# A change to a kernel

A Trainium2 kernel in Tile for eight cores. Each change is traced through the code before it is run; then its result is given, and at the end why.

## The inputs

From the reference program:

~~~python
D_MODEL = 1024
BATCH = 1
SEQ = 256
DEPTH = 1
ATTN_GROUPS = ((128, 1), (512, 4), (2048, 16))
N_ATTN_GROUPS = len(ATTN_GROUPS)
ATTN_HEADS = 8
ATTN_HEAD_DIM = D_MODEL // 16
ATTN_GROUP_WIDTH = ATTN_HEADS * ATTN_HEAD_DIM
ATTN_QKV_WIDTH = N_ATTN_GROUPS * ATTN_GROUP_WIDTH
RET_HEADS = 4
RET_KEY_DIM = D_MODEL // 8
RET_VALUE_DIM = 2 * RET_KEY_DIM
RET_QK_WIDTH = RET_HEADS * RET_KEY_DIM
RET_V_WIDTH = RET_HEADS * RET_VALUE_DIM
RET_CHUNK = 128
N_BRANCHES = 2
IN_SPLITS = (ATTN_QKV_WIDTH, ATTN_QKV_WIDTH, ATTN_QKV_WIDTH,
             RET_QK_WIDTH, RET_QK_WIDTH, RET_V_WIDTH, RET_V_WIDTH,
             D_MODEL, D_MODEL)
IN_WIDTH = sum(IN_SPLITS)
N_EXPERT_GROUPS = 4
EXPERTS_PER_GROUP = 8
N_EXPERTS = N_EXPERT_GROUPS * EXPERTS_PER_GROUP
TOP_K_IN_GROUP = 2
EXPERT_FF = D_MODEL // 2
EPS = 1e-6
kernel_name = "hybrid_dilated_attn_retention_hmoe_block"
_drawn_inputs = setup_float32
def setup_float32(seed: int = 0) -> dict:
    key = jax.random.key(0)
    ks = jax.random.split(key, 16)
    f32 = jnp.float32
    nrm = lambda k, shape, fan_in: jax.random.normal(k, shape, f32) * (fan_in ** -0.5)
    gain = lambda k, shape: 1.0 + 0.01 * jax.random.normal(k, shape, f32)
    return {
        "x": jax.random.normal(ks[0], (BATCH, SEQ, D_MODEL), f32),
        "g_mix": gain(ks[1], (DEPTH, D_MODEL)),
        "w_in": nrm(ks[2], (DEPTH, D_MODEL, IN_WIDTH), D_MODEL),
        "w_attn_branch": nrm(ks[3], (DEPTH, ATTN_GROUP_WIDTH, D_MODEL), ATTN_GROUP_WIDTH),
        "w_ret_branch": nrm(ks[4], (DEPTH, RET_V_WIDTH, D_MODEL), RET_V_WIDTH),
        "w_out": nrm(ks[5], (DEPTH, D_MODEL, D_MODEL), D_MODEL),
        "g_ffn": gain(ks[6], (DEPTH, D_MODEL)),
        "w_group_router": nrm(ks[7], (DEPTH, D_MODEL, N_EXPERT_GROUPS), D_MODEL),
        "b_group_router": 0.01 * jax.random.normal(ks[8], (DEPTH, N_EXPERT_GROUPS), f32),
        "w_expert_router": nrm(ks[9], (DEPTH, D_MODEL, N_EXPERTS), D_MODEL),
        "b_expert_router": 0.01 * jax.random.normal(ks[10], (DEPTH, N_EXPERTS), f32),
        "w_gate": nrm(ks[11], (DEPTH, N_EXPERTS, D_MODEL, EXPERT_FF), D_MODEL),
        "w_up": nrm(ks[12], (DEPTH, N_EXPERTS, D_MODEL, EXPERT_FF), D_MODEL),
        "w_down": nrm(ks[13], (DEPTH, N_EXPERTS, EXPERT_FF, D_MODEL), EXPERT_FF),
        "g_final": gain(ks[14], (D_MODEL,)),
    }
def setup_float32(seed=0):
    import zlib
    import numpy as np
    out = dict(_drawn_inputs(seed))
    spreads = {}
    factors = {'b_group_router': 3.907, 'b_expert_router': 8.0, 'g_final': 33.124, 'g_ffn': 3.133}
    for name, (base, spread) in spreads.items():
        noise = np.random.default_rng([zlib.crc32(name.encode()), seed]).standard_normal(out[name].shape)
        drawn = base * np.exp(spread * noise) if base else spread * noise
        out[name] = __import__('jax').numpy.asarray(drawn.astype(out[name].dtype))
    for name, factor in factors.items():
        out[name] = (out[name] * factor).astype(out[name].dtype)
    return out
def setup_inputs():
    return {k: jnp.asarray(v).astype(jnp.bfloat16) for k, v in setup_float32(0).items()}
~~~

## The kernel

This version passes the check below.

~~~python
from contextlib import ExitStack
import numpy as np
from concourse import mybir
import concourse.bass as bass
BF = mybir.dt.bfloat16
F32 = mybir.dt.float32
RG = [list(range(8))]
ALU = mybir.AluOpType
ACT = mybir.ActivationFunctionType
AX = mybir.AxisListType.X
SH = ("core_a", "core_b", "hbm")
EPS = 1e-6
LOAD_AHEAD_US = 2.3
def input_shard_spec():
    return {
        "w_attn_branch": (None, None, SH),
        "w_ret_branch": (None, None, SH),
        "w_out": (None, None, SH),
        "w_gate": (None, SH, None, None),
        "w_up": (None, SH, None, None),
        "w_down": (None, SH, None, None),
    }
def _per_core():
    t = np.zeros((8, 128, 4), np.float32)
    for c in range(8):
        t[c] = (0.125 if c < 3 else 1.0, -(2.0 ** -(c + 1)), np.log1p(-(2.0 ** (-5.0 - c // 2))), -0.5 * np.log(128.0))
    return t
def kernel(tc, ins, outs):
    nc = tc.nc
    out = outs[0]
    pc_d = nc.inline_tensor(_per_core(), name="per_core")
    I32 = mybir.dt.int32
    ps_mm = nc.tensor.matmul
    V, A, PE, GP = nc.vector, nc.scalar, nc.tensor, nc.gpsimd
    with tc.sbuf_pool(name="sb", bufs=1) as sb, tc.psum_pool(name="ps", bufs=1) as psp, ExitStack() as es:
        def b1(shape, dt=F32):
            return psp.tile(shape, dt, name="b1", tag="b1", bufs=4)
        def b2(shape, dt=F32):
            return psp.tile(shape, dt, name="b2", tag="b2", bufs=2)
        def T(shape, dt, name, tag=None):
            return sb.tile(shape, dt, name=name, tag=tag or name)
        def dep(i, on):
            tc.add_manual_dep(i.ins, on.ins.name, mybir.DependencyInfo(mybir.DependencyClass.Sync, mybir.DependencyReason.DATA), reason="dma order")
        x = T([128, 2, 1024], BF, "x")
        nc.sync.dma_start(out=x[:, 0], in_=ins["x"][0, 0:128, :])
        A.dma_start(out=x[:, 1], in_=ins["x"][0, 128:256, :])
        gv = T([8, 128], BF, "gv")
        nc.sync.dma_start(out=gv[:], in_=ins["g_mix"][0].rearrange("(k p) -> k p", p=128))
        WG = T([128, 4, 8, 512], BF, "WG")
        WU = T([128, 4, 8, 512], BF, "WU")
        WD = T([128, 4, 4, 1024], BF, "WD")
        chunks = []
        for W, nm in ((WG, "w_gate"), (WU, "w_up")):
            for h in range(4):
                for e in range(4):
                    src = ins[nm][0, e].rearrange("(k p) c -> p k c", p=128)
                    chunks.append((W[:, e, h * 2:(h + 1) * 2], src[:, h * 2:(h + 1) * 2]))
        for q in range(4):
            for e in range(4):
                chunks.append((WD[:, e, :, q * 256:(q + 1) * 256], ins["w_down"][0, e, :, q * 256:(q + 1) * 256].rearrange("(k p) c -> p k c", p=128)))
        dst, src = chunks.pop()
        chunks += [(dst[:, 2 * h:2 * h + 2], src[:, 2 * h:2 * h + 2]) for h in range(2)]
        for n in range(2):
            nc.sync.dma_start(out=chunks[n][0], in_=chunks[n][1])
        pid = nc.sync.partition_id()
        win = ins["w_in"][0].rearrange("(k p) c -> p k c", p=128)
        wt = T([128, 8, 512], BF, "wt")
        wv = T([128, 8, 320], BF, "wv")
        wrq = T([128, 8, 128], BF, "wrq")
        wrk = T([128, 8, 128], BF, "wrk")
        wgr = T([128, 8, 128], BF, "wgr")
        wga = T([128, 8, 128], BF, "wga")
        wgb = T([128, 8, 128], BF, "wgb")
        chain = []
        def big(dst, src, us):
            i = nc.sync.dma_start(out=dst, in_=src)
            ahead = 0.0
            for j, d in reversed(chain):
                if ahead >= LOAD_AHEAD_US:
                    dep(i, j)
                    break
                ahead += d
            chain.append((i, us))
        small = []
        def ld(dst, off, n=64):
            if small:
                o, i = small.pop(0)
                nc.sync.dma_start(out=o, in_=i)
            big(dst, win[:, :, bass.ds(off, n)], n / 88 if n < 256 else n / 163)
        hd = pid * 64
        rh = (pid // 2) * 128
        pc = T([128, 4], F32, "pc")
        nc.sync.dma_start(out=pc[:], in_=pc_d[bass.ds(pid, 1), :, :].rearrange("o p c -> p (o c)"))
        for h in range(2):
            big(wt[:, 4 * h:4 * h + 4], win[:, 4 * h:4 * h + 4, bass.ds(pid * 512, 512)], 1.57)
        gr8 = T([8, 128], BF, "gr8")
        nc.sync.dma_start(out=gr8[:], in_=ins["g_final"][:].rearrange("(q f) -> q f", q=8))
        row = T([1, 141], BF, "row")
        other = (pid // 2) * 8 + ((pid + 1) % 2) * 4
        bgr, ber = ins["b_group_router"], ins["b_expert_router"]
        small += [(row[:, 0:128], ins["g_ffn"][0:1, bass.ds(pid * 128, 128)]), (row[:, 128:132], bgr[:, :]), (row[:, 132:133], bgr[:, bass.ds(pid // 2, 1)]),
                 (row[:, 133:137], ber[:, bass.ds(pid * 4, 4)]), (row[:, 137:141], ber[:, bass.ds(other, 4)])]
        gcol = T([128, 1], BF, "gcol")
        wgo = T([128, 4], BF, "wgo")
        weo = T([128, 32], BF, "weo")
        small += [(gcol[:], ins["g_ffn"][0, bass.ds(pid * 128, 128)].rearrange("(p o) -> p o", o=1)),
                  (wgo[:], ins["w_group_router"][0, bass.ds(pid * 128, 128), :]), (weo[:], ins["w_expert_router"][0, bass.ds(pid * 128, 128), :])]
        ld(wrq[:], rh + 4608, 128)
        ld(wrk[:], rh + 5120, 128)
        ld(wv[:, :, 64:320], rh * 2 + 5632, 256)
        ld(wv[:, :, 0:64], hd + 4096)
        ld(wgr[:], pid * 128 + 6656, 128)
        ld(wga[:], pid * 128 + 7680, 128)
        ld(wgb[:], pid * 128 + 8704, 128)
        wa = T([128, 4, 128], BF, "wa")
        big(wa[:], ins["w_attn_branch"][0].rearrange("(p t) n -> p t n", t=4), 0.36)
        wrb = T([128, 8, 128], BF, "wrb")
        big(wrb[:], ins["w_ret_branch"][0].rearrange("(p t) n -> p t n", t=8), 0.79)
        for o, n in small:
            nc.sync.dma_start(out=o, in_=n)
        wo = T([128, 8, 128], BF, "wo")
        big(wo[:], ins["w_out"][0].rearrange("(p t) n -> p t n", t=8), 0.79)
        for n, (dst, src) in enumerate(chunks[2:]):
            big(dst, src, 0.79 if n < 36 else 0.05)
        es.enter_context(tc.manual_schedule(engines={mybir.EngineType.PE, mybir.EngineType.Activation, mybir.EngineType.DVE}))
        Di = T([128, 256], I32, "Di")
        GP.iota(Di[:], pattern=[[-1, 256]], base=128, channel_multiplier=1)
        bk_i = T([8, 128], I32, "bk_i")
        iota = T([128, 32], BF, "iota")
        wz = T([128, 512], BF, "wz")
        V.memset(wz[:], 0.0)
        ones_b = T([128, 128], BF, "ones_b")
        V.memset(ones_b[:], 1.0)
        mhalf = T([128, 2], F32, "mhalf")
        GP.memset(mhalf[:], -0.5)
        GP.iota(bk_i[:], pattern=[[-1, 8], [0, 16]], base=0, channel_multiplier=1)
        GP.iota(iota[:], pattern=[[1, 32]], base=1, channel_multiplier=0, allow_small_or_imprecise_dtypes=True)
        ident = T([128, 128], BF, "ident")[:]
        tri = T([128, 128], BF, "tri")[:]
        selm = T([128, 2, 32], BF, "selm")
        blk = T([8, 128], BF, "blk")
        X16 = T([128, 256], I32, "X16")
        X4 = T([128, 256], I32, "X4")
        mbs = T([128, 768], BF, "mbs")
        dts = T([128, 256], F32, "dts")
        bia = T([128, 256], F32, "bia")
        identf = T([128, 128], F32, "identf")
        quadf = T([128, 128], F32, "quadf")
        def cmp(out, in_, v, op):
            V.tensor_scalar(out=out, in0=in_, scalar1=v, scalar2=None, op0=op)
        V.memset(selm[:], 0.0)
        cmp(ident, Di[:, 0:128], 128, ALU.is_equal)
        cmp(X16[:], Di[:], 15, ALU.bitwise_and)
        cmp(X4[:], Di[:], 3, ALU.bitwise_and)
        V.tensor_scalar(out=dts[:], in0=Di[:], scalar1=-1.0, scalar2=128.0, op0=ALU.mult, op1=ALU.add)
        cmp(blk[:], bk_i[:], 0, ALU.is_equal)
        def warm(n):
            w = b1([128, 512])
            for _ in range(n):
                ps_mm(w[:], lhsT=wz[:, 0:128], rhs=wz[:], start=True, stop=True)
        junk = T([128, 1024], BF, "junk", "ats")
        junk2 = T([128, 1024], BF, "junk2", "hT")
        ss = T([128, 2], F32, "ss")
        rstd = T([128, 2], F32, "rstd")
        def rms(ssum, r):
            n, w = r.shape
            V.tensor_scalar(out=r, in0=ssum, scalar1=EPS, scalar2=None, op0=ALU.add)
            return GP.tensor_tensor(out=r, in0=r, in1=mhalf[0:n, 0:w], op=ALU.pow)
        warm(10)
        A.activation(junk[:], x[:, 0], ACT.Square, scale=1.0 / 32, accum_out=ss[:, 0:1])
        V.scalar_tensor_tensor(out=junk2[:], in0=x[:, 1], scalar=1.0 / 1024, in1=x[:, 1], op0=ALU.mult, op1=ALU.mult, accum_out=ss[:, 1:2])
        gp = b1([128, 8], BF)
        PE.transpose(gp[:], gv[:], ident[0:8, 0:8])
        r1 = rms(ss[:], rstd[:])
        dh = T([128, 2, 128], BF, "dh")
        dlo = T([128, 2, 128], BF, "dlo")
        for b in range(2):
            V.tensor_scalar(out=dh[:, b], in0=ident, scalar1=rstd[:, b:b + 1], scalar2=None, op0=ALU.mult)
            V.scalar_tensor_tensor(out=dlo[:, b], in0=ident, scalar=rstd[:, b:b + 1], in1=dh[:, b], op0=ALU.mult, op1=ALU.subtract)
        gT = T([128, 8], F32, "gT")
        V.tensor_copy(out=gT[:], in_=gp[:])
        hT = T([128, 8, 256], BF, "hT")
        for b in range(2):
            for h in range(2):
                xp = b1([128, 4, 128])
                sl = slice(b * 128, (b + 1) * 128)
                ks = slice(4 * h, 4 * h + 4)
                for k in range(4):
                    xk = x[:, b, (4 * h + k) * 128:(4 * h + k + 1) * 128]
                    ps_mm(xp[:, k], lhsT=xk, rhs=dh[:, b], start=True, stop=False)
                    ps_mm(xp[:, k], lhsT=xk, rhs=dlo[:, b], start=False, stop=True)
                if b == 0 and h == 1:
                    for k in range(4):
                        A.activation(hT[:, 4 + k, sl], xp[:, k], ACT.Copy, scale=gT[:, 4 + k:5 + k])
                else:
                    V.tensor_tensor(out=hT[:, ks, sl], in0=xp[:], in1=gT[:, ks].unsqueeze(2).broadcast_to([128, 4, 128]), op=ALU.mult)
        vpid = nc.vector.partition_id()
        xow = T([128, 2, 128], BF, "xow")
        cmp(identf[:], Di[:, 0:128], 128, ALU.is_equal)
        cmp(quadf[:], X16[:, 0:128], 0, ALU.is_equal)
        cmp(tri, Di[:, 0:128], 128, ALU.is_le)
        for b in range(2):
            cmp(selm[:, b, 16 * b:16 * b + 16], X16[:, 0:16], 0, ALU.is_equal)
        dep(GP.affine_select(out=dts[:], in_=dts[:], pattern=[[1, 256]], compare_op=ALU.is_ge, fill=1e6, base=0, channel_multiplier=-1), r1)
        A.activation(dts[:], dts[:], ACT.Exp, scale=pc[:, 2:3], bias=pc[:, 3:4])
        dep(GP.tensor_scalar(out=bia[:], in0=Di[:], scalar1=pc[:, 1:2], scalar2=None, op0=ALU.mult), r1)
        GP.affine_select(out=bia[:], in_=bia[:], pattern=[[-1, 256]], compare_op=ALU.is_ge, fill=-1e30, base=128, channel_multiplier=1)
        GP.affine_select(out=mbs[:, 0:256], in_=bia[:], pattern=[[1, 256]], compare_op=ALU.is_ge, fill=-1e30, base=0, channel_multiplier=-1)
        for g, X in ((1, X16), (2, X4)):
            V.scalar_tensor_tensor(out=mbs[:, g * 256:(g + 1) * 256], in0=X[:], scalar=-1e30, in1=bia[:], op0=ALU.mult, op1=ALU.add)
        gfin = T([128, 128], F32, "gfin")
        gff = T([128, 141], F32, "gff")
        def projT(wt):
            p = b1([128, 256])
            for k in range(8):
                ps_mm(p[:], lhsT=wt[:, k], rhs=hT[:, k], start=k == 0, stop=k == 7)
            return p
        rq = T([128, 256], BF, "rq")
        rk = T([128, 256], BF, "rk")
        ath = T([64, 8, 256], BF, "ath")
        eva = T([128, 4, 256], BF, "eva")
        evr = T([128, 8, 256], BF, "evr")
        mgA = T([128, 8, 256], BF, "mgA")
        lgA = T([128, 8, 28], F32, "lgA")
        h2 = T([128, 8, 2, 128], BF, "h2")
        xr = T([128, 2, 128], F32, "xr")
        rsb = [T([128, 2, 256], BF, f"rsb{q}") for q in range(4)]
        fin = T([128, 2, 8, 128], BF, "fin")
        dsts = [ath, eva, evr, mgA, lgA, h2, xr] + rsb + [fin]
        cc = es.enter_context(tc.collective(replica_groups=RG, shared_outs=[t[:] for t in dsts], sems=len(dsts) + 3))
        free = list(cc.sems)
        def gather(dst, src, pat):
            r = free.pop(0)
            inc = cc.remote_dma_broadcast_einops(dst, src, remote_sem=r, **pat)
            cc.wait_inc(r, inc, acquire=[dst])
        ats = T([64, 8, 256], BF, "ats")
        for m in range(4):
            p = b1([128, 256])
            for k in range(8):
                ps_mm(p[:], lhsT=wt[:, k, m * 128:(m + 1) * 128], rhs=hT[:, k], start=k == 0, stop=k == 7)
            if m % 2 == 0:
                for h in range(2):
                    A.activation(ats[:, 2 * m + h], p[h * 64:(h + 1) * 64], ACT.Copy, scale=pc[0:64, 0:1])
            else:
                for h in range(2):
                    V.tensor_scalar(out=ats[:, 2 * m + h], in0=p[h * 64:(h + 1) * 64], scalar1=pc[0:64, 0:1], scalar2=None, op0=ALU.mult)
        gather(ath[:], ats[:], dict(rearrange="R p S f -> S p R f"))
        va = T([128, 2, 320], BF, "va")
        vb = T([128, 2, 2, 64], BF, "vb")
        def vproj(b):
            p = b1([128, 320])
            for k in range(8):
                ps_mm(p[:], lhsT=hT[:, k, b * 128:(b + 1) * 128], rhs=wv[:, k], start=k == 0, stop=k == 7)
            A.copy(out=va[:, b], in_=p[:])
        A.copy(out=rq[:], in_=projT(wrq)[:])
        V.tensor_copy(out=rk[:], in_=projT(wrk)[:])
        V.tensor_copy(out=xow[:], in_=x[:, :, bass.ds(vpid * 128, 128)])
        vproj(0)
        vproj(1)
        gb = b1([128, 288])
        ps_mm(gb[:, 0:128], lhsT=blk[:], rhs=gr8[:], start=True, stop=True)
        ps_mm(gb[:, 128:269], lhsT=ones_b[0:1, :], rhs=row[:], start=True, stop=True)
        A.copy(out=gfin[:], in_=gb[:, 0:128])
        A.copy(out=gff[:], in_=gb[:, 128:269])
        AT0 = T([128, 256], BF, "AT0")
        AT1 = T([128, 128], BF, "AT1")
        at = b1([128, 384])
        ps_mm(at[:, 0:256], lhsT=rk[:, 0:128], rhs=rq[:], start=True, stop=True)
        ps_mm(at[:, 256:384], lhsT=rk[:, 128:256], rhs=rq[:, 128:256], start=True, stop=True)
        V.tensor_tensor(out=AT0[:], in0=at[:, 0:256], in1=dts[:], op=ALU.mult)
        V.tensor_tensor(out=AT1[:], in0=at[:, 256:384], in1=dts[:, 0:128], op=ALU.mult)
        grp = b1([128, 2, 128])
        th = T([128, 2, 128], F32, "th")
        for i in range(2):
            for k in range(8):
                ps_mm(grp[:, i], lhsT=hT[:, k, i * 128:(i + 1) * 128], rhs=wgr[:, k], start=k == 0, stop=k == 7)
        A.activation(th[:], grp[:], ACT.Tanh, scale=0.5)
        y = b2([128, 2, 512])
        ps_mm(y[:, 0, 0:256], lhsT=AT0[:, 0:128], rhs=va[:, 0, 64:320], start=True, stop=True)
        ps_mm(y[:, 1, 0:256], lhsT=AT0[:, 128:256], rhs=va[:, 0, 64:320], start=True, stop=False)
        ps_mm(y[:, 1, 0:256], lhsT=AT1[:], rhs=va[:, 1, 64:320], start=False, stop=True)
        st = T([128, 2, 6], F32, "st")
        mv = T([128, 2, 2], F32, "mv")
        rs_ = T([128, 2], F32, "rs_")
        for i in range(2):
            V.bn_stats(out=st[:, i], in_=y[:, i, 0:256])
            V.bn_aggr(out=mv[:, i], in_=st[:, i])
        rms(mv[:, :, 1], rs_[:])
        oat = T([64, 256], BF, "oat")
        ort = T([128, 256], BF, "ort")
        mneg = T([128, 2], F32, "mneg")
        den = T([128, 2], F32, "den")
        rd = T([128, 2], F32, "rd")
        S = [b1([128, 3, 128]), b2([128, 3, 256])]
        for i in range(2):
            nk = 128 * (i + 1)
            for g in range(3):
                ps_mm(S[i][:, g, 0:nk], lhsT=ident, rhs=mbs[:, g * 256 + 256 - nk:(g + 1) * 256], start=g == 0 or g == 2 * i, stop=False, skip_group_check=True)
        for i in range(2):
            nk = 128 * (i + 1)
            for g in range(3):
                qq = ath[:, (0, 2, 1)[g]]
                kk = ath[:, (3, 5, 4)[g]]
                ps_mm(S[i][:, g, 0:nk], lhsT=qq[:, i * 128:(i + 1) * 128], rhs=kk[:, 0:nk], start=False, stop=True, skip_group_check=True)
        P = [T([128, 3, 128 * (i + 1)], BF, f"P{i}") for i in range(2)]
        PT = [T([128, 3 * (i + 1), 128], BF, f"PT{i}") for i in range(2)]
        def soft(i):
            nk = 128 * (i + 1)
            V.tensor_reduce(out=mneg[:, i:i + 1], in_=S[i][:, :, 0:nk], axis=mybir.AxisListType.XY, op=ALU.max, negate=True)
            A.activation(P[i][:], S[i][:, :, 0:nk], ACT.Exp, bias=mneg[:, i:i + 1], accum_out=den[:, i:i + 1])
        def scale(i):
            V.reciprocal(out=rd[:, i:i + 1], in_=den[:, i:i + 1])
            V.tensor_scalar(out=P[i][:], in0=P[i][:], scalar1=rd[:, i:i + 1], scalar2=None, op0=ALU.mult)
        def ptr(i):
            pt = b1([128, 3 * (i + 1), 128], BF)
            for j in range(3 * (i + 1)):
                PE.transpose(pt[:, j], P[i][:].rearrange("p g (n c) -> p (g n) c", c=128)[:, j], ident)
            V.tensor_copy(out=PT[i][:], in_=pt[:])
        def oval(i):
            o = b1([64, 128])
            nb = 3 * (i + 1)
            for j in range(nb):
                g, kb = (0, 2, 1)[j // (i + 1)], j % (i + 1)
                ps_mm(o[:], lhsT=va[:, kb, 0:64] if g == 2 else vb[:, kb, g], rhs=PT[i][:, j], start=j == 0, stop=j == nb - 1)
            A.copy(out=oat[:, i * 128:(i + 1) * 128], in_=o[:])
        vt = b1([128, 2, 2, 64], BF)
        for g in range(2):
            for b in range(2):
                PE.transpose(vt[:, b, g], ath[:, 6 + g, b * 128:(b + 1) * 128], ident[0:64, 0:64])
        sw = T([128, 2, 128], F32, "sw")
        yn = T([128, 2, 128], F32, "yn")
        og = T([128, 2, 128], BF, "og")
        soft(0)
        V.scalar_tensor_tensor(out=sw[:], in0=th[:], scalar=1.0, in1=grp[:], op0=ALU.add, op1=ALU.mult)
        soft(1)
        for i in range(2):
            V.tensor_scalar(out=yn[:, i], in0=y[:, i, bass.ds((vpid % 2) * 128, 128)], scalar1=mv[:, i, 0:1], scalar2=rs_[:, i:i + 1], op0=ALU.subtract, op1=ALU.mult)
        V.scalar_tensor_tensor(out=og[:], in0=yn[:], scalar=0.5, in1=sw[:], op0=ALU.mult, op1=ALU.mult)
        scale(0)
        V.tensor_copy(out=vb[:], in_=vt[:])
        otp = b1([128, 256], BF)
        for i in range(2):
            PE.transpose(otp[:, i * 128:(i + 1) * 128], og[:, i], ident)
        V.tensor_copy(out=ort[:], in_=otp[:])
        gather(evr[:], ort[:], dict(repeat="R (q t) f -> S (R q) t f", sizes=dict(t=8)))
        scale(1)
        ptr(0)
        ptr(1)
        oval(0)
        oval(1)
        gather(eva[:], oat[:], dict(repeat="R (q t) f -> S (R q) t f", sizes=dict(t=4)))
        sga = T([128, 256], F32, "sga", "X4")
        sgb = T([128, 256], F32, "sgb", "bia")
        for w, sg in ((wgb, sgb), (wga, sga)):
            A.activation(sg[:], projT(w)[:], ACT.Tanh, scale=0.5)
            V.tensor_scalar(out=sg[:], in0=sg[:], scalar1=0.5, scalar2=0.5, op0=ALU.mult, op1=ALU.add)
        gcf = T([128, 1], F32, "gcf")
        V.tensor_copy(out=gcf[:], in_=gcol[:])
        wr = T([128, 8, 13], F32, "wr")
        wr2 = wr[:].rearrange("p (j t) c -> p j t c", t=2)
        we2 = weo[:].rearrange("p (j t e) -> p j t e", t=2, e=4)
        def gmul(o, i):
            V.tensor_scalar(out=o, in0=i, scalar1=gcf[:], scalar2=None, op0=ALU.mult)
        gmul(wr[:, :, 0:4], wgo[:].unsqueeze(1).broadcast_to([128, 8, 4]))
        gmul(wr2[:, :, :, 4], wgo[:].unsqueeze(2).broadcast_to([128, 4, 2]))
        gmul(wr[:, :, 5:9], weo[:].rearrange("p (s e) -> p s e", e=4))
        for t in range(2):
            gmul(wr2[:, :, t, 9:13], we2[:, :, 1 - t])
        ones8 = T([128, 8], F32, "ones8")
        V.memset(ones8[:], 1.0)
        yx = T([128, 2, 1024], BF, "yx")
        V.memset(yx[:], 0.0)
        warm(6)
        pb = b1([128, 256])
        pa = b1([128, 256])
        for r in range(8):
            ps_mm(pb[:], lhsT=wrb[:, r], rhs=evr[:, r], start=r == 0, stop=r == 7)
        for r in range(4):
            ps_mm(pa[:], lhsT=wa[:, r], rhs=eva[:, r], start=r == 0, stop=r == 3)
        m1 = T([128, 256], F32, "m1")
        m2 = T([128, 256], F32, "m2")
        mg = T([128, 256], BF, "mg")
        V.tensor_tensor(out=m2[:], in0=sgb[:], in1=pb[:], op=ALU.mult)
        V.tensor_tensor(out=m1[:], in0=sga[:], in1=pa[:], op=ALU.mult)
        V.tensor_tensor(out=mg[:], in0=m1[:], in1=m2[:], op=ALU.add)
        gather(mgA[:], mg[:], dict(repeat="R (q t) f -> S (R q) t f", sizes=dict(t=8)))
        xt = b1([128, 256])
        xk = b1([128, 2, 128])
        for b in range(2):
            ps_mm(xt[:, b * 128:(b + 1) * 128], lhsT=xow[:, b], rhs=ident, start=b == 0, stop=False, skip_group_check=True)
        for b in range(2):
            ps_mm(xk[:, b], lhsT=ident, rhs=xow[:, b], start=b == 0, stop=False, skip_group_check=True)
        warm(10)
        for t in range(8):
            ps_mm(xt[:], lhsT=wo[:, t], rhs=mgA[:, t], start=False, stop=t == 7, skip_group_check=True)
        for b in range(2):
            for t in range(8):
                ps_mm(xk[:, b], lhsT=mgA[:, t, b * 128:(b + 1) * 128], rhs=wo[:, t], start=False, stop=t == 7, skip_group_check=True)
        x2T = T([128, 256], F32, "x2T", "wrq")
        sqT = T([128, 256], F32, "sqT", "m1")
        V.tensor_copy(out=x2T[:], in_=xt[:])
        A.activation(sqT[:], xt[:], ACT.Square, scale=1.0 / 32)
        lgp = b1([128, 8, 2, 14])
        for b in range(2):
            sl = slice(b * 128, (b + 1) * 128)
            ps_mm(lgp[:, :, b, 0:13], lhsT=x2T[:, sl], rhs=wr[:], start=True, stop=True)
        for b in range(2):
            sl = slice(b * 128, (b + 1) * 128)
            ps_mm(lgp[:, :, b, 13], lhsT=sqT[:, sl], rhs=ones8[:], start=True, stop=True)
        lgs = T([128, 8, 2, 14], F32, "lgs")
        h2o = T([128, 2, 128], BF, "h2o")
        x2e = T([128, 2, 128], F32, "x2e")
        x2k = T([128, 2, 128], F32, "x2k", "m2")
        V.tensor_copy(out=lgs[:], in_=lgp[:])
        gather(lgA[:], lgs[:].rearrange("p s b c -> p s (b c)"), dict(rearrange="R p S f -> S p R f"))
        V.tensor_tensor(out=h2o[:], in0=xk[:], in1=gff[:, 0:128].unsqueeze(1).broadcast_to([128, 2, 128]), op=ALU.mult)
        gather(h2[:].rearrange("p r b f -> p r (b f)"), h2o[:].rearrange("p b f -> p (b f)"), dict(repeat="R p f -> S p R f"))
        A.copy(out=x2e[:], in_=xk[:])
        warm(16)
        lg = T([128, 2, 14], F32, "lg")
        V.tensor_reduce(out=lg[:].rearrange("p b c -> p (b c)"), in_=lgA[:].rearrange("p r f -> p f r"), axis=AX, op=ALU.add)
        rstd2 = T([128, 2], F32, "rstd2")
        rms(lg[:, :, 13], rstd2[:])
        lo = T([128, 2, 13], F32, "lo")
        for b in range(2):
            V.scalar_tensor_tensor(out=lo[:, b], in0=lg[:, b, 0:13], scalar=rstd2[:, b:b + 1], in1=gff[:, 128:141], op0=ALU.mult, op1=ALU.add)
        gmx = T([128, 2], F32, "gmx")
        top = T([128, 2, 8], F32, "top")
        V.tensor_reduce(out=gmx[:], in_=lo[:, :, 0:4], axis=AX, op=ALU.max)
        for b in range(2):
            V.max(out=top[:, b], in_=lo[:, b, 5:13])
        on = T([128, 2], F32, "on")
        V.tensor_tensor(out=on[:], in0=lo[:, :, 4], in1=gmx[:], op=ALU.is_ge)
        sel = T([128, 2, 8], F32, "sel")
        V.tensor_tensor(out=sel[:], in0=lo[:, :, 5:13], in1=top[:, :, 1:2].broadcast_to([128, 2, 8]), op=ALU.is_ge)
        selo = T([128, 2, 4], BF, "selo")
        V.tensor_tensor(out=selo[:], in0=sel[:, :, 0:4], in1=on[:].unsqueeze(2).broadcast_to([128, 2, 4]), op=ALU.mult)
        ed = T([128, 2, 13], F32, "ed")
        V.tensor_tensor(out=ed[:, :, 0:5], in0=lo[:, :, 0:5], in1=gmx[:].unsqueeze(2).broadcast_to([128, 2, 5]), op=ALU.subtract)
        V.tensor_tensor(out=ed[:, :, 5:13], in0=lo[:, :, 5:13], in1=top[:, :, 0:1].broadcast_to([128, 2, 8]), op=ALU.subtract)
        ex = T([128, 2, 13], F32, "ex")
        A.activation(ex[:], ed[:], ACT.Exp)
        pos = b1([128, 2, 4])
        ps_mm(pos[:, 0], lhsT=tri, rhs=selo[:, 0], start=True, stop=True)
        ps_mm(pos[:, 1], lhsT=ones_b[:], rhs=selo[:, 0], start=True, stop=False)
        ps_mm(pos[:, 1], lhsT=tri, rhs=selo[:, 1], start=False, stop=True)
        posm = T([128, 2, 4], F32, "posm")
        rhl = T([128, 2, 2], BF, "rhl")
        V.tensor_copy(out=rhl[:, 0], in_=rstd2[:])
        V.tensor_tensor(out=rhl[:, 1], in0=rstd2[:], in1=rhl[:, 0], op=ALU.subtract)
        V.tensor_tensor(out=posm[:], in0=pos[:], in1=selo[:], op=ALU.mult)
        warm(4)
        disp = T([128, 2, 4, 32], BF, "disp")
        V.tensor_tensor(out=disp[:].rearrange("p b e s -> p (b e) s"), in0=iota.unsqueeze(1).broadcast_to([128, 8, 32]),
                        in1=posm[:].rearrange("p b e -> p (b e)").unsqueeze(2).broadcast_to([128, 8, 32]), op=ALU.is_equal)
        exs = T([128, 2, 8], F32, "exs")
        gs = T([128, 2], F32, "gs")
        esum = T([128, 2], F32, "esum")
        V.tensor_tensor(out=exs[:], in0=ex[:, :, 5:13], in1=sel[:], op=ALU.mult)
        V.tensor_reduce(out=gs[:], in_=ex[:, :, 0:4], axis=AX, op=ALU.add)
        V.tensor_reduce(out=esum[:], in_=exs[:], axis=AX, op=ALU.add)
        V.tensor_tensor(out=esum[:], in0=esum[:], in1=gs[:], op=ALU.mult)
        V.reciprocal(out=esum[:], in_=esum[:])
        V.scalar_tensor_tensor(out=gs[:], in0=rstd2[:], scalar=0.5, in1=rstd2[:], op0=ALU.mult, op1=ALU.mult)
        V.tensor_tensor(out=gs[:], in0=gs[:], in1=esum[:], op=ALU.mult)
        gwo = T([128, 2, 4], F32, "gwo")
        V.tensor_tensor(out=gwo[:], in0=exs[:, :, 0:4], in1=gs[:].unsqueeze(2).broadcast_to([128, 2, 4]), op=ALU.mult)
        hs = T([128, 8, 128], BF, "hs", "wt")
        for hf in range(2):
            hp = b1([128, 4, 128])
            for k in range(4):
                kk = hf * 4 + k
                for b in range(2):
                    ps_mm(hp[:, k], lhsT=h2[:, kk, b], rhs=disp[:, b].rearrange("p e s -> p (e s)"),
                          start=b == 0, stop=b == 1)
            (V.tensor_copy if hf == 0 else A.copy)(out=hs[:, hf * 4:(hf + 1) * 4], in_=hp[:])
        dG = T([128, 2, 4, 32], BF, "dG")
        V.tensor_tensor(out=dG[:].rearrange("p b e s -> p (b e) s"), in0=disp[:].rearrange("p b e s -> p (b e) s"),
                        in1=gwo[:].rearrange("p b e -> p (b e)").unsqueeze(2).broadcast_to([128, 8, 32]), op=ALU.mult)
        warm(2)
        dgp = b1([128, 2, 128], BF)
        for b in range(2):
            PE.transpose(dgp[:, b], dG[:, b].rearrange("p e s -> p (e s)"), ident)
        dGT = T([128, 2, 128], BF, "dGT")
        A.copy(out=dGT[:], in_=dgp[:])
        ovf = T([128, 2, 4], BF, "ovf")
        gov = T([128, 2, 4], F32, "gov")
        rhb = T([128, 2], F32, "rhb")
        few = T([1, 1], F32, "few")
        flag = T([1, 1], I32, "flag")
        V.tensor_scalar(out=ovf[:], in0=posm[:], scalar1=32.0, scalar2=None, op0=ALU.is_gt)
        V.tensor_tensor(out=gov[:], in0=gwo[:], in1=ovf[:], op=ALU.mult)
        V.tensor_scalar(out=rhb[:], in0=rstd2[:], scalar1=0.5, scalar2=None, op0=ALU.mult)
        cnt = b1([1, 8])
        ps_mm(cnt[:], lhsT=ones_b[:, 0:1], rhs=ovf[:].rearrange("p b e -> p (b e)"), start=True, stop=True)
        V.tensor_reduce(out=few[:], in_=cnt[:], axis=AX, op=ALU.add)
        V.tensor_scalar(out=flag[:], in0=few[:], scalar1=1.0, scalar2=None, op0=ALU.min)
        ET = mybir.EngineType
        many = nc.values_load(flag[0:1, 0:1], min_val=0, max_val=1)
        rsl = b1([128, 1])
        for b in range(2):
            for j in range(2):
                ps_mm(rsl[:], lhsT=disp[:, b].rearrange("p e s -> p (e s)"), rhs=rhl[:, j, b:b + 1], start=b + j == 0, stop=b + j == 2)
        rsh = T([128, 1], F32, "rsh")
        A.activation(rsh[:], rsl[:], ACT.Copy, scale=0.5)
        G = b1([128, 512])
        U = b1([128, 512])
        def up(o, W, sl):
            for k in range(8):
                for e in range(4):
                    ps_mm(o[e * 32:(e + 1) * 32], lhsT=hs[:, k, e * 32:(e + 1) * 32], rhs=W[:, e, k, sl], start=k == 0, stop=k == 7,
                          tile_position=(0, e * 32), skip_group_check=True)
        thg = T([128, 512], F32, "thg", "ats")
        hid = T([128, 512], BF, "hid", "x")
        up(G, WG, slice(0, 512))
        A.activation(thg[:], G[:], ACT.Tanh, scale=rsh[:])
        V.scalar_tensor_tensor(out=thg[:], in0=thg[:], scalar=1.0, in1=G[:], op0=ALU.add, op1=ALU.mult)
        up(U, WU, slice(0, 512))
        for h in range(2):
            sl = slice(h * 256, (h + 1) * 256)
            V.tensor_tensor(out=hid[:, sl], in0=thg[:, sl], in1=U[:, sl], op=ALU.mult)
        hdp = b1([128, 4, 128], BF)
        for k in range(4):
            PE.transpose(hdp[:, k], hid[:, k * 128:(k + 1) * 128], ident)
        hdT = T([128, 4, 128], BF, "hdT")
        V.tensor_copy(out=hdT[:], in_=hdp[:])
        ysb = [T([128, 2, 256], BF, f"ysb{q}", ("wga", "wgb", "wgr", "wrk")[q]) for q in range(4)]
        Ys = [T([128, 256], BF, f"Ys{q}") for q in range(4)]
        def down(q):
            Y = b2([128, 256])
            for e in range(4):
                for k in range(4):
                    ps_mm(Y[e * 32:(e + 1) * 32, :], lhsT=hdT[:, k, e * 32:(e + 1) * 32], rhs=WD[:, e, k, q * 256:(q + 1) * 256],
                          start=k == 0, stop=k == 3, tile_position=(0, e * 32), skip_group_check=True)
            A.copy(out=Ys[q][:], in_=Y[:])
        def warm2(n):
            w = b2([128, 512])
            for _ in range(n):
                ps_mm(w[:], lhsT=wz[:, 0:128], rhs=wz[:], start=True, stop=True)
        def combine(q):
            p = [b1([128, 256]), b1([128, 256])]
            for b in range(2):
                ps_mm(p[b][:], lhsT=ident, rhs=yx[:, b, q * 256:(q + 1) * 256], start=True, stop=False)
            for b in range(2):
                ps_mm(p[b][:], lhsT=dGT[:, b], rhs=Ys[q][:], start=False, stop=True)
            V.tensor_copy(out=ysb[q][:, 0], in_=p[0][:])
            (V.tensor_copy if q == 0 else A.copy)(out=ysb[q][:, 1], in_=p[1][:])
            gather(rsb[q][:], ysb[q][:], dict(rearrange="R (S a) b c -> S (R a) b c"))
        def reduce(q):
            for b in range(2):
                for h in range(2):
                    ps_mm(z[b][q * 32:(q + 1) * 32], lhsT=selm[:, h], rhs=rsb[q][:, b, h * 128:(h + 1) * 128], start=False, stop=h == 1,
                          tile_position=(0, q * 32), skip_group_check=True)
        down(0)
        warm2(4)
        down(1)
        warm2(2)
        h2b = T([128, 8, 128], BF, "h2b", "hT")
        h2T = T([128, 8, 128], BF, "h2T", "wgr")
        hx = T([128, 4, 128], BF, "hx")
        gcu = T([128, 1], F32, "gcu")
        rcu = T([128, 1], F32, "rcu")
        with tc.If(many, preferred_fallthrough_block=False):
            with tc.For_i(0, 8) as i:
                b, e = i // 4, i % 4
                V.tensor_copy(out=h2b[:], in_=h2[:, :, bass.ds(b, 1)].rearrange("p k o f -> p (k o) f"))
                V.tensor_copy(out=gcu[:], in_=gov[:].rearrange("p b e -> p (b e)")[:, bass.ds(i, 1)])
                V.tensor_copy(out=rcu[:], in_=rhb[:, bass.ds(b, 1)])
                tp = b1([128, 8, 128], BF)
                for k in range(8):
                    PE.transpose(tp[:, k], h2b[:, k], ident)
                V.tensor_copy(out=h2T[:], in_=tp[:])
                Gx = b1([128, 512])
                Ux = b1([128, 512])
                for o, W in ((Gx, WG), (Ux, WU)):
                    for k in range(8):
                        ps_mm(o[:], lhsT=h2T[:, k], rhs=W[:, bass.ds(e, 1), k].rearrange("p o c -> p (o c)"), start=k == 0, stop=k == 7)
                A.activation(thg[:], Gx[:], ACT.Tanh, scale=rcu[:])
                V.scalar_tensor_tensor(out=thg[:], in0=thg[:], scalar=1.0, in1=Gx[:], op0=ALU.add, op1=ALU.mult)
                V.scalar_tensor_tensor(out=hid[:], in0=Ux[:], scalar=gcu[:], in1=thg[:], op0=ALU.mult, op1=ALU.mult)
                hp = b1([128, 4, 128], BF)
                for k in range(4):
                    PE.transpose(hp[:, k], hid[:, k * 128:(k + 1) * 128], ident)
                V.tensor_copy(out=hx[:], in_=hp[:])
                Yx = b2([128, 1024])
                for hf in range(2):
                    for k in range(4):
                        ps_mm(Yx[:, hf * 512:(hf + 1) * 512], lhsT=hx[:, k], rhs=WD[:, bass.ds(e, 1), k, hf * 512:(hf + 1) * 512].rearrange("p o c -> p (o c)"),
                              start=k == 0, stop=k == 3)
                yb = yx[:, bass.ds(b, 1)].rearrange("p o c -> p (o c)")
                V.tensor_tensor(out=yb, in0=Yx[:], in1=yb, op=ALU.add)
        epsc = T([128, 1], F32, "epsc")
        V.memset(epsc[:], EPS)
        dum = T([128, 1], F32, "dum")
        A.activation(dum[:], epsc[:], ACT.Sqrt)
        combine(0)
        down(2)
        V.tensor_copy(out=x2k[:], in_=x2e[:])
        gather(xr[:].rearrange("p b f -> p (b f)"), x2k[:].rearrange("p b f -> p (b f)"), dict(rearrange="R (S a) f -> S (R a) f"))
        combine(1)
        combine(2)
        down(3)
        combine(3)
        z = [b1([128, 128]) for _ in range(2)]
        for b in range(2):
            for q in range(4):
                ps_mm(z[b][q * 32:(q + 1) * 32], lhsT=identf[:, q * 32:(q + 1) * 32], rhs=xr[:, b], start=True, stop=False,
                      tile_position=(0, q * 32), skip_group_check=True)
        for q in range(4):
            reduce(q)
        jk = T([128, 2, 128], BF, "jk")
        ssz = T([128, 2], F32, "ssz")
        for b in range(2):
            A.activation(jk[:, b], z[b][:], ACT.Square, scale=1.0 / 32, accum_out=ssz[:, b:b + 1])
        sz = b1([128, 2])
        rz = T([128, 2], F32, "rz")
        ps_mm(sz[:], lhsT=quadf[:], rhs=ssz[:], start=True, stop=True)
        A.activation(rz[:], sz[:], ACT.Sqrt, bias=epsc[:])
        x3 = T([128, 2, 128], F32, "x3", "Di")
        for b in range(2):
            V.tensor_tensor(out=x3[:, b], in0=z[b][:], in1=gfin[:], op=ALU.mult)
        V.reciprocal(out=rz[:], in_=rz[:])
        fo = T([128, 2, 128], BF, "fo")
        V.tensor_scalar(out=fo[:, 0], in0=x3[:, 0], scalar1=rz[:, 0:1], scalar2=None, op0=ALU.mult)
        A.activation(fo[:, 1], x3[:, 1], ACT.Copy, scale=rz[:, 1:2])
        for b in range(2):
            for h in range(2):
                gather(fin[:, b, 4 * h:4 * h + 4], fo[64 * h:64 * h + 64, b], dict(repeat="R (d a) f -> S (R a) d f", sizes=dict(d=4)))
        for b in range(2):
            for h in range(2):
                (nc.sync, A)[h].dma_start(out=out[0, b * 128:b * 128 + 128, h * 512:(h + 1) * 512], in_=fin[:, b, 4 * h:4 * h + 4].rearrange("p d f -> p (d f)"))
~~~

## The check

Each version is built for the chip and then run in the instruction-level simulator with its race detector on. The run must end, and the outputs must be finite and agree with the reference within bounds. A version can fail by a data race, a semaphore race, a deadlock, NaN or inf, wrong values, a read of memory that it has not written, or a refusal by the build. The simulator fills memory that was never written with NaN and refuses most reads of bytes that still belong to an earlier tile. Tile gives a tile its slot at its first write; tiles of one tag take their slots in the order in which the code first writes them, while other ready work may be reordered; a deadlock over slots is found when the kernel is built.

## Change 1, to the kernel above

~~~diff
--- before.py
+++ after.py
@@ -2,6 +2,7 @@
 import numpy as np
 from concourse import mybir
 import concourse.bass as bass
+from concourse.replica_groups import get_cc_xor_peer_info
 BF = mybir.dt.bfloat16
 F32 = mybir.dt.float32
 RG = [list(range(8))]
@@ -69,8 +70,7 @@
         wrq = T([128, 8, 128], BF, "wrq")
         wrk = T([128, 8, 128], BF, "wrk")
         wgr = T([128, 8, 128], BF, "wgr")
-        wga = T([128, 8, 128], BF, "wga")
-        wgb = T([128, 8, 128], BF, "wgb")
+        wgx = T([128, 8, 256], BF, "wgx")
         chain = []
         def big(dst, src, us):
             i = nc.sync.dma_start(out=dst, in_=src)
@@ -110,8 +110,7 @@
         ld(wv[:, :, 64:320], rh * 2 + 5632, 256)
         ld(wv[:, :, 0:64], hd + 4096)
         ld(wgr[:], pid * 128 + 6656, 128)
-        ld(wga[:], pid * 128 + 7680, 128)
-        ld(wgb[:], pid * 128 + 8704, 128)
+        ld(wgx[:], (pid % 2) * 1024 + (pid // 2) * 256 + 7680, 256)
         wa = T([128, 4, 128], BF, "wa")
         big(wa[:], ins["w_attn_branch"][0].rearrange("(p t) n -> p t n", t=4), 0.36)
         wrb = T([128, 8, 128], BF, "wrb")
@@ -220,13 +219,14 @@
         ath = T([64, 8, 256], BF, "ath")
         eva = T([128, 4, 256], BF, "eva")
         evr = T([128, 8, 256], BF, "evr")
+        grv = T([128, 256], F32, "grv", "bia")
         mgA = T([128, 8, 256], BF, "mgA")
         lgA = T([128, 8, 28], F32, "lgA")
         h2 = T([128, 8, 2, 128], BF, "h2")
         xr = T([128, 2, 128], F32, "xr")
         rsb = [T([128, 2, 256], BF, f"rsb{q}") for q in range(4)]
         fin = T([128, 2, 8, 128], BF, "fin")
-        dsts = [ath, eva, evr, mgA, lgA, h2, xr] + rsb + [fin]
+        dsts = [ath, eva, evr, grv, mgA, lgA, h2, xr] + rsb + [fin]
         cc = es.enter_context(tc.collective(replica_groups=RG, shared_outs=[t[:] for t in dsts], sems=len(dsts) + 3))
         free = list(cc.sems)
         def gather(dst, src, pat):
@@ -330,12 +330,19 @@
         sw = T([128, 2, 128], F32, "sw")
         yn = T([128, 2, 128], F32, "yn")
         og = T([128, 2, 128], BF, "og")
+        sgx = T([128, 2, 256], F32, "sgx")
+        gx = [b1([128, 256]) for _ in range(2)]
+        for j in range(2):
+            for k in range(8):
+                ps_mm(gx[j][:], lhsT=wgx[:, k, j * 128:(j + 1) * 128], rhs=hT[:, k], start=k == 0, stop=k == 7)
         soft(0)
         V.scalar_tensor_tensor(out=sw[:], in0=th[:], scalar=1.0, in1=grp[:], op0=ALU.add, op1=ALU.mult)
         soft(1)
         for i in range(2):
             V.tensor_scalar(out=yn[:, i], in0=y[:, i, bass.ds((vpid % 2) * 128, 128)], scalar1=mv[:, i, 0:1], scalar2=rs_[:, i:i + 1], op0=ALU.subtract, op1=ALU.mult)
         V.scalar_tensor_tensor(out=og[:], in0=yn[:], scalar=0.5, in1=sw[:], op0=ALU.mult, op1=ALU.mult)
+        for j in range(2):
+            A.activation(sgx[:, j], gx[j][:], ACT.Tanh, scale=0.5)
         scale(0)
         V.tensor_copy(out=vb[:], in_=vt[:])
         otp = b1([128, 256], BF)
@@ -344,16 +351,18 @@
         V.tensor_copy(out=ort[:], in_=otp[:])
         gather(evr[:], ort[:], dict(repeat="R (q t) f -> S (R q) t f", sizes=dict(t=8)))
         scale(1)
+        V.tensor_scalar(out=sgx[:], in0=sgx[:], scalar1=0.5, scalar2=0.5, op0=ALU.mult, op1=ALU.add)
+        r = free.pop(0)
+        for arm in tc.SwitchCoreId([mybir.EngineType.Pool], n=128):
+            peer = get_cc_xor_peer_info(arm.logical, 1)
+            cc.remote_dma(grv[:], sgx[:, 1 - arm.logical % 2], remote_sem=r, pid=peer.peer_pid, routing_id=peer.peer_routing_id,
+                          dma_engine_mask=peer.peer_dma_mask)
+        cc.wait_inc(r, 16, acquire=[grv[:]])
         ptr(0)
         ptr(1)
         oval(0)
         oval(1)
         gather(eva[:], oat[:], dict(repeat="R (q t) f -> S (R q) t f", sizes=dict(t=4)))
-        sga = T([128, 256], F32, "sga", "X4")
-        sgb = T([128, 256], F32, "sgb", "bia")
-        for w, sg in ((wgb, sgb), (wga, sga)):
-            A.activation(sg[:], projT(w)[:], ACT.Tanh, scale=0.5)
-            V.tensor_scalar(out=sg[:], in0=sg[:], scalar1=0.5, scalar2=0.5, op0=ALU.mult, op1=ALU.add)
         gcf = T([128, 1], F32, "gcf")
         V.tensor_copy(out=gcf[:], in_=gcol[:])
         wr = T([128, 8, 13], F32, "wr")
@@ -371,17 +380,17 @@
         yx = T([128, 2, 1024], BF, "yx")
         V.memset(yx[:], 0.0)
         warm(6)
-        pb = b1([128, 256])
-        pa = b1([128, 256])
+        pab = b1([128, 2, 256])
         for r in range(8):
-            ps_mm(pb[:], lhsT=wrb[:, r], rhs=evr[:, r], start=r == 0, stop=r == 7)
+            ps_mm(pab[:, 1], lhsT=wrb[:, r], rhs=evr[:, r], start=r == 0, stop=r == 7)
         for r in range(4):
-            ps_mm(pa[:], lhsT=wa[:, r], rhs=eva[:, r], start=r == 0, stop=r == 3)
+            ps_mm(pab[:, 0], lhsT=wa[:, r], rhs=eva[:, r], start=r == 0, stop=r == 3)
         m1 = T([128, 256], F32, "m1")
         m2 = T([128, 256], F32, "m2")
         mg = T([128, 256], BF, "mg")
-        V.tensor_tensor(out=m2[:], in0=sgb[:], in1=pb[:], op=ALU.mult)
-        V.tensor_tensor(out=m1[:], in0=sga[:], in1=pa[:], op=ALU.mult)
+        own, oth = vpid % 2, (vpid + 1) % 2
+        V.tensor_tensor(out=m1[:], in0=sgx[:, bass.ds(own, 1)].rearrange("p o f -> p (o f)"), in1=pab[:, bass.ds(own, 1)].rearrange("p o f -> p (o f)"), op=ALU.mult)
+        V.tensor_tensor(out=m2[:], in0=grv[:], in1=pab[:, bass.ds(oth, 1)].rearrange("p o f -> p (o f)"), op=ALU.mult)
         V.tensor_tensor(out=mg[:], in0=m1[:], in1=m2[:], op=ALU.add)
         gather(mgA[:], mg[:], dict(repeat="R (q t) f -> S (R q) t f", sizes=dict(t=8)))
         xt = b1([128, 256])
@@ -524,7 +533,7 @@
             PE.transpose(hdp[:, k], hid[:, k * 128:(k + 1) * 128], ident)
         hdT = T([128, 4, 128], BF, "hdT")
         V.tensor_copy(out=hdT[:], in_=hdp[:])
-        ysb = [T([128, 2, 256], BF, f"ysb{q}", ("wga", "wgb", "wgr", "wrk")[q]) for q in range(4)]
+        ysb = [T([128, 2, 256], BF, f"ysb{q}", ("wrq", "wo", "wgr", "wrk")[q]) for q in range(4)]
         Ys = [T([128, 256], BF, f"Ys{q}") for q in range(4)]
         def down(q):
             Y = b2([128, 256])
~~~

### Trace

1. Hunks in order.
 - Import of `get_cc_xor_peer_info`.
 - `wga` and `wgb` (2048 B each per partition) become `wgx` [128,8,256] BF, 4096 B.
 - Two `ld` calls become one of 256 columns.
 - New `grv` [128,256] F32 on tag "bia", added to `dsts`, so the semaphore count grows.
 - New `sgx` [128,2,256] F32 and two `b1` tiles `gx`, with 16 matmuls before `soft(0)`.
 - Two Tanh activations after `og`.
 - A tensor_scalar on `sgx`, a `SwitchCoreId` with `cc.remote_dma`, and a `wait_inc(r, 16)`.
 - `sga`, `sgb` and their `projT` calls go.
 - `pb` and `pa` become halves of `pab`; `m1` and `m2` use indices from `vpid`.
 - `ysb[0]` and `ysb[1]` move to tags "wrq" and "wo".

2. Columns loaded. The offset is `(pid % 2) * 1024 + (pid // 2) * 256 + 7680`. Core 0 gets 7680..7935, the attention gate for cores 0 and 1. Core 1 gets 8704..8959, the retention gate for cores 0 and 1. Core 5 gets 1024+512+7680 = 9216..9471. In the old code cores 4 and 5 took `pid * 128 + 8704` = 9216 and 9344, so the pair's columns match. Core 7 ends at 1024+768+7680+256 = 9728. IN_WIDTH is 3*1536 + 512 + 512 + 1024 + 1024 + 2048 = 9728, so the last column is inside.

3. Queue of small loads. `small` holds 8 entries. Six `ld` calls pop six, where seven did before; `for o, n in small` issues the other two. `wgo` and `weo` are therefore still loaded before their reads.

4. Which half belongs to whom? `sgx[:, j]` is the gate for the pair's core j. An even core owns half 0 (its own attention gate) and sends `1 - arm.logical % 2` = 1. An odd core owns half 1 (retention) and sends half 0. `pab[:, 0]` is the attention product and `pab[:, 1]` the retention one. Even core: `own` = 0, so m1 = attention gate × pab[:,0]; `grv` carries retention gates and meets `oth` = 1. Odd core: m1 = retention gate × pab[:,1], and grv (attention) × pab[:,0]. The sum is the old `m1 + m2` for both parities, provided that `arm.logical` has the parity of `partition_id`, which no printed line defines.

5. PSUM slots of `b1`, four in all. First writes run gb, at, grp, S[0], vt, gx0, gx1, otp, pt0, pt1, o0, o1. Can gx1 block for ever? If the slots are taken in turn, they go gb s0, at s1, grp s2, S[0] s3, vt s0, gx0 s1, gx1 s2. Then gx0 needs `at` released: `AT0` and `AT1` are far earlier on VectorE. gx1 then needs grp released: its last reader is `sw`, behind the VectorE half of `soft(0)`. That reads S[0], whose matmuls precede gx on TensorE. Neither `sw` nor `soft(0)` depends on gx, so no cycle forms.

6. Next trips, if the slots are still taken in turn: otp takes s3 and waits for the Exp of `soft(0)`. pt0 takes s0 after the `vb` copy. pt1 takes s1 after Tanh of gx0. o0 takes s2 after Tanh of gx1. ScalarE order is Exp 0, Exp 1, Tanh 0, Tanh 1; Exp 1 needs S[1], a `b2` tile written before gx. Every release comes from work that precedes its waiter. Later, `pab` replaces two tiles with one, which eases the xt, xk and warm sequence.

7. `pab` is 2*256*4 = 2048 B, exactly one bank. The retention group ends at r == 7 before the attention group issues `start` in the same bank. The Trainium skill's PSUM page says such a start clears written-bits over the whole bank but leaves the data. Nothing accumulates into half 1 afterwards, so the sum survives for VectorE.

8. Operands of m1 and m2: one SBUF and one PSUM input each, within the limit of one PSUM tensor input per VectorE instruction. `y[:, i, bass.ds((vpid % 2) * 128, 128)]` is the same kind of register-offset PSUM read. Shapes are [128,256] on all three operands.

9. `sgx`: ScalarE writes both halves, VectorE rescales them in place, and the remote DMA and m1 read them afterwards. Tile tracks those dependencies. Nothing overwrites sgx after the send.

10. Semaphores: `dsts` now has 13 entries, giving 16. Consumers: ath, evr, grv, eva, mgA, lgA, h2, xr, four rsb, four fin = 16. `free.pop(0)` never runs dry, and `r` is used by this exchange alone. Each core receives from one peer; whether its send adds the 16 that `wait_inc(r, 16, ...)` waits for lies in lines not shown.

11. `grv` on tag "bia": can a peer write there while `bia` is in use? Readers of bia are the GpSimd `affine_select` into `mbs[:, 0:256]` and two VectorE operations, all traced before `grv` is created. `grv` is handed over through `shared_outs` when the collective opens, so its slot must follow bia's release, and the collective's ready signals tell peers that the outputs are available. Whether a point-to-point send waits on those signals as a broadcast does lies in lines not shown. The removed `sgb` no longer competes for the tag.

12. Can the exchange hang? For data, each Pool arm waits only for local sgx. That needs `scale(1)` and the Tanh pair, neither of which needs a peer's grv. Both members send before either needs grv in `m2`, so there is no circular wait. The arms contain only the Pool send, and the evr gather is traced before it.

13. Tags: "wrq" goes wrq, `x2T`, `ysb[0]`. x2T's last reads are the `lgp` matmuls, long before `combine(0)`. "wo" is last read by the xk matmuls, before `ysb[1]`. ysb needs 1024 B in 2048 B slots. "X4" keeps its first tile only. Net SBUF growth is about 2 KiB; the large tiles leave ample room.

14. Weighing. Indices, slots, semaphores and tags all close on printed lines. The riskiest access is the peer's write into `grv` over `bia`; `shared_outs=[t[:] for t in dsts]`, opened after bia's readers, closes it. What remains open is the unseen behaviour of `SwitchCoreId` and `remote_dma`. The version should pass.

Verdict before the run: it passes the check (chance of passing: 77 in 100).

### Result

The version was refused by the build.

~~~text
ValueError: Not enough space for pool "sb" with 209.59375 kb per partition, max_allocated=0 in MemoryType.SB. There was 207.8740234375 kb per partition left
Pool allocated at kernel.py:46
~~~

## Trying a fix

The message says that pool "sb" asks for 209.59375 kb per partition where 207.8740234375 kb is left, an excess of about 1.72 kb. Replacing `wga` and `wgb` by `wgx` keeps 4096 B, `grv` shares "bia", and removing `sga` and `sgb` frees nothing, because "X4" and "bia" remain. Only `sgx = T([128, 2, 256], F32, "sgx")` opens a new tag, of 2 * 256 * 4 = 2048 B. Without it the total is 207.59375 kb, which fits. One repair is to give `sgx` a finished slot. Tag "wv" holds 8 * 320 * 2 = 5120 B; `vproj(1)` makes its last read before the `gx` matmuls, and no later tile uses it. Tags "wrq" and "wrk" would also be large enough, but later tiles would then have to wait for the send out of `sgx`.

~~~diff
--- before.py
+++ after.py
@@ -331,5 +331,5 @@
         yn = T([128, 2, 128], F32, "yn")
         og = T([128, 2, 128], BF, "og")
-        sgx = T([128, 2, 256], F32, "sgx")
+        sgx = T([128, 2, 256], F32, "sgx", "wv")
         gx = [b1([128, 256]) for _ in range(2)]
         for j in range(2):
~~~

The pool falls by 2048 B to 207.59375 kb, about 0.28 kb below the limit. The first Tanh into `sgx` must now wait for the matmuls of `vproj(1)`, which TensorE issues earlier and which need nothing from `sgx`, so no slot cycle arises. The refusal may have hidden a fault in the paired exchange: the count of 16, the arms of `SwitchCoreId`, or the peer's write into `grv`. Those remain the main risk, and a pass is still more likely. Chance of passing: 74 in 100.

The patched version passed the check.

The run confirms that the pool fits once `sgx` shares "wv", and the whole change passes in the simulator; the patched version was not run on a chip. The patch cures the fault and gives up no part of the change. "Only `sgx` ... opens a new tag" is false: `wgx` opens one too, but replaces `wga` and `wgb` byte for byte. Tag "wgr", last read by the `grp` matmuls, would also hold `sgx`.

## Why change 1 failed

With `bufs=1`, and no tile setting its own `bufs`, a pool takes one slot per tag, as large as the tag's largest tile, and the build requires the sum to fit. Before the change the tags summed to 212,576 B, which left 287 B, and the gates `sga` and `sgb` took none of it because they reused "X4" and "bia".

On a chip. The build refuses this version, so no program exists and nothing reaches a chip.

The trace in hindsight. Step 13 went wrong: "Net SBUF growth is about 2 KiB; the large tiles leave ample room." The growth is right, 2048 B, but the room was assumed and never added up. That large tiles occupy the pool says nothing about what is left beside them.

The Trainium skill's SBUF page gives about 208 KiB usable per partition. `WG`, `WU` and `WD` alone take 98,304 B, and all tags of the passing kernel sum to 212,576 B. Even against a full 208 KiB (212,992 B) that leaves 416 B, so 2048 B more could not fit.

Step 9 followed `sgx` through its writers and readers but did not ask where a tag of its own would be placed. Step 14 then said that "Indices, slots, semaphores and tags all close on printed lines", which rested on the unsummed claim. Step 11 lists the readers of `bia` but leaves out the in-place `GP.affine_select(out=bia[:], in_=bia[:], ...)`; it too stands before `grv`, so nothing turned on it. The counts in steps 2, 3 and 10 (column 9728, eight small loads, 16 semaphores) hold.

To carry over. When a change adds an SBUF tag or enlarges the largest tile of one, sum every tag at its largest tile, in bytes per partition rounded up to 32, times its `bufs`, and compare with the roughly 208 KiB usable; where the sum comes close, the limit that the build reports decides. Growth of 2 KiB can only be called small once the remaining room is known.
